# A change to a kernel

A Trainium2 kernel in raw Bass. Each change is traced through the code before it is run; then its result is given, and at the end why.

## The inputs

From the reference program:

~~~python
D_MODEL = 1024
BATCH = 1
SEQ = 1024
DEPTH = 1
DEC_BATCH = 8
DEC_SEQ = 8
PAST_LEN = 4096
PAGE_SIZE = 128
N_HEADS = 8
N_KV = 2
REP = N_HEADS // N_KV
HEAD_DIM = 64
Q_WIDTH = N_HEADS * HEAD_DIM
KV_WIDTH = N_KV * HEAD_DIM
WINDOW = 128
ATT_BLOCK = 128
W_BUF = min(WINDOW, PAST_LEN)
N_BUCKETS = 32
MAX_DISTANCE = 128
C_GROUPS = 4
C_CHUNK = 128
C_WIDTH = 512
C_GDIM = C_WIDTH // C_GROUPS
PLE_DIM = 256
PEER_HEADS = 8
N_KEYS = 128
N_EXPERTS = N_KEYS * N_KEYS
PEER_TOPK = 16
PEER_DKEY = 256
PEER_DHALF = PEER_DKEY // 2
PEER_BLOCK = 128
IN_WIDTH = Q_WIDTH + 2 * KV_WIDTH + 2 * C_WIDTH + 2 * D_MODEL
ALPHA = (2.0 * DEPTH) ** 0.25
BETA = (8.0 * DEPTH) ** -0.25
LN_EPS = 1e-5
NEG = -1e30
kernel_name = 'hybrid_swa_sink_gmlp_peer_step'
_drawn_inputs = setup_inputs
def setup_inputs(seed: int = 0) -> dict:
    key = jax.random.key(seed)
    ks = list(jax.random.split(key, 28))
    def nrm(shape, scale):
        return jax.random.normal(ks.pop(), shape, jnp.float32) * scale
    L = DEPTH
    return {
        'x_prompt': nrm((BATCH, SEQ, D_MODEL), 1.0),
        'x_sample': nrm((DEC_BATCH, DEC_SEQ, D_MODEL), 1.0),
        'cache_k_win': nrm((L, DEC_BATCH, W_BUF, N_KV, HEAD_DIM), 1.0),
        'cache_v_win': nrm((L, DEC_BATCH, W_BUF, N_KV, HEAD_DIM), 1.0),
        'p_prompt': nrm((L, BATCH, SEQ, PLE_DIM), 1.0),
        'p_sample': nrm((L, DEC_BATCH, DEC_SEQ, PLE_DIM), 1.0),
        'rel_bias_table': nrm((N_BUCKETS, N_HEADS), 0.5),
        'w_in': nrm((L, D_MODEL, IN_WIDTH), D_MODEL ** -0.5),
        'attn_sinks': nrm((L, N_HEADS), 1.0),
        'w_att_out': nrm((L, Q_WIDTH, D_MODEL), Q_WIDTH ** -0.5),
        'c_ln_g': 1.0 + nrm((L, C_WIDTH), 0.05),
        'c_ln_b': nrm((L, C_WIDTH), 0.05),
        'c_ws': nrm((L, C_GROUPS, C_CHUNK, C_CHUNK), C_CHUNK ** -0.5),
        'c_bs': 1.0 + nrm((L, C_GROUPS, C_CHUNK), 0.1),
        'w_chunk_out': nrm((L, C_WIDTH, D_MODEL), C_WIDTH ** -0.5),
        'w_o': nrm((L, D_MODEL, D_MODEL), BETA * D_MODEL ** -0.5),
        'ln1_g': 1.0 + nrm((L, D_MODEL), 0.05),
        'ln1_b': nrm((L, D_MODEL), 0.05),
        'peer_wq': nrm((L, D_MODEL, PEER_HEADS * PEER_DKEY), D_MODEL ** -0.5),
        'peer_subkeys': nrm((L, PEER_HEADS, 2, N_KEYS, PEER_DHALF), PEER_DHALF ** -0.5),
        'peer_u': nrm((L, N_EXPERTS, D_MODEL), D_MODEL ** -0.5),
        'peer_v': nrm((L, N_EXPERTS, D_MODEL), BETA),
        'w_ple_gate': nrm((L, D_MODEL, D_MODEL), D_MODEL ** -0.5),
        'w_ple_proj': nrm((L, PLE_DIM, D_MODEL), BETA * PLE_DIM ** -0.5),
        'ln2_g': 1.0 + nrm((L, D_MODEL), 0.05),
        'ln2_b': nrm((L, D_MODEL), 0.05),
    }
def setup_inputs(seed=0):
    import zlib
    import numpy as np
    out = dict(_drawn_inputs(seed))
    spreads = {}
    factors = {'attn_sinks': 8.0}
    for name, (base, spread) in spreads.items():
        noise = np.random.default_rng([zlib.crc32(name.encode()), seed]).standard_normal(out[name].shape)
        drawn = base * np.exp(spread * noise) if base else spread * noise
        out[name] = __import__('jax').numpy.asarray(drawn.astype(out[name].dtype))
    for name, factor in factors.items():
        out[name] = (out[name] * factor).astype(out[name].dtype)
    return out
~~~

## The kernel

This version passes the check below. Parts that the changes do not touch are left out, as marked.

~~~python
import math
from contextlib import ExitStack
import numpy as np
import concourse.bass as bass
from concourse import mybir
F32 = mybir.dt.float32
F16 = mybir.dt.float16
U32 = mybir.dt.uint32
ALU = mybir.AluOpType
ACT = mybir.ActivationFunctionType
X = mybir.AxisListType.X
P = 128
D = 1024
KT = D // P
PROMPT, SAMPLE = 1024, 64
T = PROMPT + SAMPLE
NB = PROMPT // P
SEQS, NEW = 8, 8
# ... lines 19 to 24 left out
PH, HALVES, KEYS, TOPK = 8, 2, 128, 16
HK = PH * TOPK
GB = 3
FETCH = GB * P
DENSE = T - FETCH
STARTS = [DENSE + b * P for b in range(GB)] + list(range(0, DENSE, P))
LAST = len(STARTS) - 1
ROWS = 8
# ... lines 33 to 36 left out
EPS = 1e-5
# ... lines 38 to 55 left out
class Space:
# ... lines 57 to 60 left out
    def sb(self, name, shape, dt=F32):
        return self.stack.enter_context(self.nc.sbuf_tensor(f"{self.stage}_{name}", shape, dt))
    def psum(self, name, shape, dt=F32):
        return self.stack.enter_context(self.nc.psum_tensor(f"{self.stage}_{name}", shape, dt))
    def sem(self, name):
        self.taken.append(self.nc.alloc_semaphore(f"{self.stage}_{name}"))
        return self.taken[-1]
# ... lines 68 to 73 left out
def layer_norm_stats(dve, src, rows, stats, mv, var_ready, rstd_ready, count, eps=EPS):
    for c, part in enumerate(src):
        dve.bn_stats(stats[:rows, c, :], part)
    dve.drain()
    dve.bn_aggr(mv[:rows, :], stats[:rows, 0:len(src), :])
    dve.drain()
    dve.tensor_scalar(mv[:rows, 1:2], mv[:rows, 1:2], eps, None, ALU.add).then_inc(var_ready, 1)
    dve.wait_ge(rstd_ready, count)
def inverse_deviation(pool, rows, mv, power, rstd, var_ready, rstd_ready, count):
    pool.wait_ge(var_ready, count)
    pool.tensor_tensor(rstd[:rows, :], mv[:rows, 1:2], power[:rows, :], ALU.pow).then_inc(rstd_ready, 1)
def project_stage(nc, a):
    PIECE, SLOTS = W_PIECE, 4
    PIECES = IN_W // PIECE
    with ExitStack() as stack:
# ... lines 89 to 98 left out
        stats, mv, rstd = s.sb("stats", [P, 1, 6]), s.sb("mv", [P, 2]), s.sb("rstd", [P, 1])
        power = s.sb("power", [P, 1])
# ... lines 101 to 107 left out
        const_loaded = s.sem("const_loaded")
# ... lines 109 to 113 left out
        var_ready, rstd_ready = s.sem("var_ready"), s.sem("rstd_ready")
        with nc.Block() as block:
            @block.sync
            def _(sp):
# ... lines 118 to 125 left out
                sp.dma_start(gain[:], a.c_ln_g).then_inc(const_loaded, 16)
                sp.dma_start(shift[:], a.c_ln_b).then_inc(const_loaded, 16)
# ... lines 128 to 212 left out
            def _(dve):
# ... lines 214 to 221 left out
                dve.tensor_tensor(rev[:], ps[0:HEADS, 7, 0:TOEP], outside[:], ALU.add).then_inc(bias_made, 1)
# ... lines 223 to 228 left out
                dve.wait_ge(const_loaded, 32)
# ... lines 230 to 248 left out
def mix_prompt_stage(nc, a):
    RING = 4
    with ExitStack() as stack:
# ... lines 252 to 263 left out
        yt = s.sb("yt", [P, 2, 8, P])
        ps = s.psum("ps", [P, 8, 512])
        const_loaded, ws_ready = s.sem("const_loaded"), s.sem("ws_ready")
        loaded = s.sems("loaded", RING)
# ... lines 268 to 277 left out
        def z_ready(eng, n, ring):
            eng.wait_ge(loaded[ring], (n - ring) * (16 // RING) + (32 if ring == RING - 1 else 16))
        def four(bank):
            return ps[:, bank, :].rearrange("p (j t) -> p j t", j=4)
        with nc.Block() as block:
# ... lines 283 to 285 left out
            def _(sp):
                def load(n):
                    sp.dma_start(za[:, n % RING], a.z[n + 1, :, 0:ZG]).then_inc(loaded[n % RING], 16)
                load(0)
                load(-1)
                for dst, src in ((ident, a.c_ident), (ws, a.wsT), (tril, a.c_tril), (bs, a.bsT), (sink, a.sink_rows),
                                 (bias[:, :, P:2 * P], toeplitz(P))):
                    sp.dma_start(dst[:], src).then_inc(const_loaded, 16)
# ... lines 294 to 297 left out
                for n in range(NB):
# ... lines 299 to 303 left out
                    sp.dma_start(a.yT[:, :, n * P:(n + 1) * P], yt[:, n % 2]).then_inc(y_stored[n % 2], 16)
                sp.dma_start(a.k_prompt, a.z[NB, :, ZKV:ZKV + KVW]).then_inc(const_loaded, 16)
                sp.dma_start(a.v_prompt, a.z[NB, :, ZKV + KVW:ZU]).then_inc(const_loaded, 16)
                sp.wait_ge(const_loaded, 8 * 16)
# ... lines 308 to 310 left out
            def _(pe):
# ... lines 312 to 330 left out
                pe.wait_ge(const_loaded, 6 * 16)
                pe.wait_ge(loaded[RING - 1], 16)
# ... lines 333 to 361 left out
            def _(act):
# ... lines 363 to 373 left out
                def body(n, ring):
# ... lines 375 to 381 left out
                    act.activation(yt[:, slot, 0:4, :], four(4), ACT.Copy).then_inc(ya_read, 1)
# ... lines 383 to 387 left out
            def _(dve):
                dve.wait_ge(const_loaded, 6 * 16)
# ... lines 390 to 405 left out
                def gmlp_and_softmax(n, ring, slot):
# ... lines 407 to 414 left out
                    dve.tensor_copy(yt[:, slot, 4:8, :], four(6)).then_inc(ycT_read, 1)
# ... lines 416 to 434 left out
class SplitWeights:
# ... lines 436 to 438 left out
        self.source, self.first = a.w_merge, first
# ... lines 440 to 442 left out
    def room(self, space):
# ... lines 444 to 446 left out
    def load(self, sp, j):
        if j > 1:
            sp.wait_ge(self.ready, j - 1)
        sp.dma_start(self.piece[:, j % 2], self.source[:, self.first + j * self.PIECE:self.first + (j + 1) * self.PIECE, :]).then_inc(self.loaded[j % 2], 16)
# ... lines 451 to 457 left out
def mix_sample_stage(nc, a, weights):
    S4 = SEQS // 4
    KA = P + NEW
    with ExitStack() as stack:
# ... lines 462 to 479 left out
        yt = s.sb("yt", [P, 8, P])
# ... lines 481 to 485 left out
        with nc.Block() as block:
            @block.sync
            def _(sp):
# ... lines 489 to 499 left out
                for q in range(4):
                    for r in range(REP):
                        row = q * 32 + r * NEW
# ... lines 503 to 514 left out
                sp.dma_start(a.yT[:, :, PROMPT:T], yt[:, :, 0:SAMPLE]).then_inc(outs, 16)
# ... lines 516 to 585 left out
            def _(dve):
# ... lines 587 to 607 left out
                for g in range(CG):
                    cols = slice(g * P, (g + 1) * P)
                    dve.scalar_tensor_tensor(yc[:, cols], ps[0:SAMPLE, 4, cols], bs[:, g:g + 1],
                                             za[0:SAMPLE, ZU + g * P:ZU + (g + 1) * P], ALU.add, ALU.mult)
                dve.drain().then_inc(yc_ready, 1)
                dve.wait_ge(exped, 1)
                dve.tensor_tensor(total[:], total[:], esink[:], ALU.add)
# ... lines 615 to 623 left out
                dve.tensor_copy(yt[:, 4:8, 0:SAMPLE],
# ... lines 625 to 627 left out
def finish_stage(nc, a, weights):
    PIECE = weights.PIECE
    OCTETS = 10
    with ExitStack() as stack:
        s = Space(nc, stack, "finish")
        wh, wl = weights.high, weights.low
        gain, shift, ident = s.sb("gain", [P, D]), s.sb("shift", [P, D]), s.sb("ident", [P, P])
        iota16, sub = s.sb("iota16", [P, TOPK], F16), s.sb("sub", [P, 2 * PH, KEYS])
        wq = s.sb("wq", [P, 2, KT, 4 * P])
        yt, gates, x = s.sb("yt", [P, 2, 8, P]), s.sb("gates", [P, 2 * D]), s.sb("x", [P, 2, D])
        yh, yl = s.sb("yh", [P, 8, P], F16), s.sb("yl", [P, 8, P], F16)
        mh, ml = s.sb("mh", [P, KT, P], F16), s.sb("ml", [P, KT, P], F16)
        t1, t2 = s.sb("t1", [P, D]), s.sb("t2", [P, D])
        x1t, xh, xl = s.sb("x1t", [P, KT, P]), s.sb("xh", [P, KT, P], F16), s.sb("xl", [P, KT, P], F16)
        stats, mv, rstd = s.sb("stats", [P, 2, 6]), s.sb("mv", [P, 2]), s.sb("rstd", [P, 1])
        minus, center, power = s.sb("minus", [P, 1]), s.sb("center", [P, 1]), s.sb("power", [P, 1])
# ... lines 644 to 655 left out
        loaded, gates_loaded, const_loaded = s.sems("loaded", 2), s.sem("gates_loaded"), s.sem("const_loaded")
# ... lines 657 to 659 left out
        o_read, var_ready, center_ready, standard = (s.sem(k) for k in ("o_read", "var_ready", "center_ready", "standard"))
# ... lines 661 to 665 left out
        def picks_by(n):
            return 16 * n + 16 * min(n, GB)
# ... lines 668 to 674 left out
        with nc.Block() as block:
            @block.sync
            def _(sp):
                def load_rows(n):
                    t0 = STARTS[n]
# ... lines 680 to 683 left out
                    sp.dma_start(yt[:, n % 2], a.yT[:, :, t0:t0 + P]).then_inc(loaded[n % 2], 16)
                    sp.dma_start(x[:, n % 2], a.x_rows[t0:t0 + P]).then_inc(loaded[n % 2], 16)
                def load_gates(n):
                    t0 = STARTS[n]
                    if n > 0:
                        sp.wait_ge(t_ready, n)
                    sp.dma_start(gates[:], z_rows[P + t0:P + t0 + P, ZG:ZW]).then_inc(gates_loaded, 16)
# ... lines 691 to 695 left out
                def store_x1(n):
# ... lines 697 to 699 left out
                    sp.dma_start(a.x1[now], x[0:rows, n % 2]).then_inc(x1_stored, 16)
# ... lines 701 to 703 left out
                def store_picks(n):
                    sp.wait_ge(picked, n + 1)
                    if n < GB:
# ... lines 707 to 709 left out
                    else:
                        sp.dma_start(a.picks[n - GB], pick[:].rearrange("p c h k -> p (c h k)")).then_inc(picks_stored, 16)
                load_rows(0)
                load_gates(0)
                for dst, src in ((ident, a.c_ident), (gain, a.ln1_g), (shift, a.ln1_b), (sub, a.subT), (iota16, a.c_iota16)):
                    sp.dma_start(dst[:], src).then_inc(const_loaded, 16)
# ... lines 716 to 720 left out
                def body(n, slot):
                    if n + 2 <= LAST:
# ... lines 723 to 728 left out
                    if n != LAST:
# ... lines 730 to 733 left out
                store_picks(LAST)
                sp.wait_ge(x1_stored, 16 * (LAST + 1))
                sp.wait_ge(xT_stored, 32 * (LAST + 1))
                sp.wait_ge(picks_stored, picks_by(LAST + 1))
            @block.tensor
            def _(pe):
                def product(bank, high, low, k0, kt, low_ready=lambda: None):
                    for c in range(2):
                        for j, (left, w) in enumerate(((high, wh), (high, wl), (low, wh))):
# ... lines 743 to 748 left out
                def transposes(bank, src):
                    for k in range(KT):
# ... lines 751 to 762 left out
                def output(n):
                    pe.wait_ge(mixT_read, n + 1)
                    product(2, mh, ml, WO, KT, lambda: pe.wait_ge(ml_ready, n + 1)).then_inc(o_full, 1)
# ... lines 766 to 769 left out
                def queries(n, j):
# ... lines 771 to 775 left out
                    for t in range(4):
                        for k in range(KT):
                            mm = pe.matmul(ps[:, 4 + j % 2, t * P:(t + 1) * P], wq[:, at % 2, k, t * P:(t + 1) * P], x1t[:, k, :],
                                           start=k == 0, stop=k == KT - 1)
# ... lines 780 to 791 left out
                pe.wait_ge(const_loaded, 80)
# ... lines 793 to 796 left out
                def body(n, slot):
                    more = n != LAST
# ... lines 799 to 812 left out
                    if n + 2 <= LAST:
# ... lines 814 to 816 left out
            def _(act):
                def high_y(n):
# ... lines 819 to 821 left out
                    act.activation(yh[:], yt[:, n % 2], ACT.Copy).then_inc(y_high, 1)
# ... lines 823 to 826 left out
                def standardize(n):
                    act.wait_ge(center_ready, n + 1)
                    act.activation(x[:, n % 2], x[:, n % 2], ACT.Identity, bias=center[:, 0:1], scale=rstd[:, 0:1]).then_inc(standard, 1)
# ... lines 830 to 851 left out
                standardize(0)
                x1_columns(0)
                def body(n, slot):
                    more = n != LAST
# ... lines 856 to 860 left out
                    if n + 2 <= LAST:
# ... lines 862 to 864 left out
                    if more:
                        standardize(n + 1)
# ... lines 867 to 874 left out
                exponentials(LAST)
            @block.gpsimd
            def _(pool):
                pool.memset(power[:], -0.5)
                pool.drain()
                def mix(n):
                    pool.wait_ge(t_ready, n + 1)
                    pool.tensor_tensor(t1[:], t1[:], t2[:], ALU.add).then_inc(mix_ready, 1)
                def normalize(n):
                    pool.wait_ge(var_ready, n + 1)
                    if n > 0:
                        pool.wait_ge(standard, n)
                    pool.tensor_tensor(rstd[:], mv[:, 1:2], power[:], ALU.pow)
                    pool.drain()
                    pool.tensor_tensor(center[:], minus[:], rstd[:], ALU.mult).then_inc(center_ready, 1)
                    pool.wait_ge(standard, n + 1)
                    pool.wait_ge(const_loaded, 80)
                    pool.tensor_tensor(x[:, n % 2], x[:, n % 2], gain[:], ALU.mult)
                    pool.drain()
                    pool.tensor_tensor(x[:, n % 2], x[:, n % 2], shift[:], ALU.add).then_inc(x1_ready, 1)
                def low_y(n):
                    pool.wait_ge(y_high, n + 1)
                    pool.tensor_tensor(yl[:], yt[:, n % 2], yh[:], ALU.subtract).then_inc(y_ready, 1)
# ... lines 898 to 907 left out
                def body(n, slot):
                    if n != LAST:
                        mix(n + 1)
                        if n + 2 <= LAST:
# ... lines 912 to 916 left out
            def _(dve):
                def gated(n):
# ... lines 919 to 922 left out
                    dve.scalar_tensor_tensor(halves(t1[:]), halves(gates[:, 0:D]), 1.0, two(0), ALU.add, ALU.mult)
                    dve.scalar_tensor_tensor(halves(t2[:]), halves(gates[:, D:2 * D]), 1.0, two(2), ALU.add, ALU.mult)
# ... lines 925 to 929 left out
                def residual(n):
                    dve.wait_ge(x_scaled, n + 1)
                    dve.wait_ge(o_full, n + 1)
                    row = x[:, n % 2]
                    dve.scalar_tensor_tensor(halves(row), two(2), 0.5 / SW, halves(row), ALU.mult, ALU.add).then_inc(o_read, 1)
# ... lines 935 to 937 left out
                    dve.bn_stats(stats[:, 0, :], row[:, 0:512])
                    dve.bn_stats(stats[:, 1, :], row[:, 512:1024])
                    dve.drain()
                    dve.bn_aggr(mv[:], stats[:])
                    dve.drain()
                    dve.tensor_scalar(minus[:], mv[:, 0:1], -1.0, None, ALU.mult)
                    dve.tensor_scalar(mv[:, 1:2], mv[:, 1:2], EPS, None, ALU.add)
                    dve.drain().then_inc(var_ready, 1)
# ... lines 946 to 968 left out
                def pairs(n):
                    sides = sv[:].rearrange("p (h c) k -> p h c k", c=2)
                    first, other = sides[:, :, 0], sides[:, :, 1]
                    dve.tensor_tensor(pair[:, :, 0:16], first[:, :, 0:1].broadcast_to([P, PH, 16]), other, ALU.add)
                    dve.tensor_tensor(pair[:, :, 16:72].rearrange("p h (i j) -> p h i j", j=8),
                                      first[:, :, 1:8].unsqueeze(3).broadcast_to([P, PH, 7, 8]),
                                      other[:, :, 0:8].unsqueeze(2).broadcast_to([P, PH, 7, 8]), ALU.add)
                    dve.tensor_tensor(pair[:, :, 72:80], first[:, :, 8:16], other[:, :, 0:1].broadcast_to([P, PH, 8]), ALU.add)
# ... lines 977 to 982 left out
                def look_up(n):
# ... lines 984 to 996 left out
                    dve.tensor_scalar(octet, octet, -1.0, 0.0, ALU.add, ALU.max)
# ... lines 998 to 1000 left out
                    dve.tensor_tensor(twice[:, 0], doubled(octet), doubled(last[:]), ALU.add)
                    dve.tensor_tensor(twice[:, 1], doubled(within), doubled(second[:]), ALU.add)
# ... lines 1003 to 1012 left out
                    for w in (8, 4, 2):
                        dve.tensor_tensor(found[:, :, 0:w], found[:, :, 0:w], found[:, :, w:2 * w], ALU.add)
                        dve.drain()
                    dve.tensor_tensor(pick[:, 0:2].rearrange("p c h k -> p (c h k)"), found[:, :, 0], found[:, :, 1], ALU.add)
                    dve.wait_ge(exp_out, n + 1)
                    dve.tensor_reduce(gsum[:], pick[:, 2], X, ALU.add)
# ... lines 1019 to 1023 left out
                    if n < GB:
                        dve.scalar_tensor_tensor(place_f[:], pick[:, 0].rearrange("p h k -> p (h k)"), float(KEYS),
                                                 pick[:, 1].rearrange("p h k -> p (h k)"), ALU.mult, ALU.add)
# ... lines 1027 to 1032 left out
                dve.wait_ge(const_loaded, 80)
                def body(n, slot):
                    more = n != LAST
# ... lines 1036 to 1047 left out
                    keys(n, 1)
                    keys(n, 2)
                    keys(n, 3)
                    pairs(n)
                in_order(body)
# ... lines 1053 to 1058 stand in the diff
        self.xh, self.xl = s.sb("xh", [P, KT, DENSE], F16), s.sb("xl", [P, KT, DENSE], F16)
# ... lines 1060 to 1074 stand in the diff
    with ExitStack() as stack:
        s = Space(nc, stack, "spread")
        weights.room(s)
        wh, wl = weights.high, weights.low
        ident, iota = s.sb("ident", [P, P]), s.sb("iota", [P, KEYS], F16)
        picks = s.sb("picks", [P, LAST + 1 - GB, 3 * HK])
# ... lines 1081 to 1085 left out
        gbuf = ahead.room[:].rearrange("p (u i t) -> p u i t", u=2, i=KEYS)
        xh, xl = s.sb("xh", [P, 2, KT, P], F16), s.sb("xl", [P, 2, KT, P], F16)
        x1, pt = s.sb("x1", [P, 2, D]), s.sb("pt", [P, 2, 2, P])
        ph, pl = s.sb("ph", [P, 2, P], F16), s.sb("pl", [P, 2, P], F16)
        tg = s.sb("tg", [P, D])
        ps = s.psum("ps", [P, 8, 512])
        const_loaded, loaded = s.sem("const_loaded"), s.sems("loaded", 2)
# ... lines 1093 to 1095 left out
        g_stored = ahead.g_stored
# ... lines 1097 to 1099 left out
        dense = range(GB, LAST + 1)
        batches = [(n, b) for n in dense for b in range((tokens(n).stop - tokens(n).start) // BT)]
        per_unit = UNIT // BT
        units = len(batches) // per_unit
        steps = [(m, part) for m in range(LAST + 1) for part in range(3)]
# ... lines 1105 to 1114 left out
        with nc.Block() as block:
            @block.sync
            def _(sp):
                def load(m):
                    t0, slot = STARTS[m], m % 2
                    now = slice(t0, t0 + P)
# ... lines 1121 to 1126 left out
                    sp.dma_start(x1[:, slot], a.x1[now]).then_inc(loaded[slot], 16)
                sp.dma_start(picks[:], a.picks.rearrange("n p c -> p n c")).then_inc(const_loaded, 16)
                sp.dma_start(ident[:], a.c_ident).then_inc(const_loaded, 16)
                sp.dma_start(iota[:], a.c_iota).then_inc(const_loaded, 16)
                for j in range(weights.PIECES):
                    weights.load(sp, j)
                load(0)
                load(1)
                ahead.load(sp, a)
# ... lines 1136 to 1144 stand in the diff
                            sp.wait_ge(base_ready, m + 1)
                            sp.dma_start(a.base[now], x1[0:now.stop - now.start, m % 2]).then_inc(base_stored, 16)
                            if m + 2 <= LAST:
                                load(m + 2)
                sp.wait_ge(base_stored, 16 * (LAST + 1))
            @block.tensor
            def _(pe):
                def columns(n):
                    i = n - GB
# ... lines 1154 to 1158 left out
                def gating(m, part):
# ... lines 1160 to 1164 left out
                    if part < 2:
                        if m > 0:
                            pe.wait_ge(pp_read, m)
                        for j, (left, w) in enumerate(((xh, wh), (xh, wl), (xl, wh))):
                            for k in range(KT):
                                mm = pe.matmul(ps[:, part, :], left[:, slot, k, :], w[:, WPG + k, part * 512:(part + 1) * 512],
                                               start=j == 0 and k == 0, stop=j == 2 and k == KT - 1)
# ... lines 1172 to 1175 left out
                    for c in range(2):
                        for j, (left, w) in enumerate(((ph, wh), (ph, wl), (pl, wh))):
# ... lines 1178 to 1181 left out
                pe.wait_ge(const_loaded, 48)
                columns(GB)
                for at, (n, b) in enumerate(batches):
# ... lines 1185 to 1195 left out
                    if b == 0 and n != LAST:
# ... lines 1197 to 1200 left out
            def _(act):
                for j in range(weights.PIECES):
                    weights.split_high(act, j)
                def gating(m, part):
                    slot = m % 2
                    if part == 0:
# ... lines 1207 to 1210 left out
                        act.activation(x1[:, slot], x1[:, slot], ACT.Copy, scale=ALPHA).then_inc(x1_scaled, 1)
# ... lines 1212 to 1216 left out
                for at, (n, b) in enumerate(batches):
                    u, r = divmod(at, per_unit)
                    if u > 1 and r == 0:
                        act.wait_ge(g_stored[u % 2], 16 * (u // 2))
                    for q in range(G):
                        act.wait_ge(g_full, at * G + q + 1)
                        act.activation(gbuf[:, u % 2, :, r * BT + QT * q:r * BT + QT * q + QT],
# ... lines 1224 to 1229 left out
            def _(dve):
                def columns(n):
                    i = n - GB
# ... lines 1233 to 1242 left out
                def gating(m, part):
# ... lines 1244 to 1248 left out
                    if part == 2:
# ... lines 1250 to 1252 left out
                        dve.scalar_tensor_tensor(halves(tg[:]), halves(tg[:]), 1.0, ps[:, 0:2, :], ALU.add, ALU.mult)
                        dve.drain()
                        dve.scalar_tensor_tensor(x1[:, m % 2], tg[:], 0.5 / SW, x1[:, m % 2], ALU.mult, ALU.add).then_inc(pp_read, 1)
                        dve.drain().then_inc(base_ready, 1)
                dve.wait_ge(const_loaded, 48)
                late = 0
                for at, (n, b) in enumerate(batches):
# ... lines 1260 to 1278 left out
def experts_stage(nc, a, ahead):
    TURNS = KEYS // ROWS
    CH = DENSE // 2
    RING = 6
    PER = 2 * GB * HK // KEYS
    HALF = GB * HK
    TILES = LAST + 1 - GB
# ... lines 1286 to 1294 stand in the diff
        yg = s.sb("yg", [P, GB, D])
        uh, ul = s.sb("uh", [P, 2, KT, P], F16), s.sb("ul", [P, 2, KT, P], F16)
        vh, vl = s.sb("vh", [P, 2, ROWS, P], F16), s.sb("vl", [P, 2, ROWS, P], F16)
        g, act_a, hf = s.sb("g", [P, 2, DENSE]), s.sb("act_a", [P, 2, DENSE]), s.sb("hf", [P, 2, DENSE])
        hh, hl = s.sb("hh", [P, 2, ROWS, DENSE], F16), s.sb("hl", [P, 2, ROWS, DENSE], F16)
        xg = s.sb("xg", [P, GB, D])
# ... lines 1301 to 1309 stand in the diff
        u_high, u_ready, v_high, v_ready = (s.sem(k) for k in ("u_high", "u_ready", "v_high", "v_ready"))
        a_full, a_read, hf_ready, hh_ready, h_ready = (s.sem(k) for k in ("a_full", "a_read", "hf_ready", "hh_ready", "h_ready"))
        y_full, y_read = s.sem("y_full"), s.sem("y_read")
        dots_done, hs_act = s.sem("dots_done"), s.sem("hs_act")
        gain_loaded, base_loaded = s.sem("gain_loaded"), s.sem("base_loaded")
        row_full, row_read = s.sem("row_full"), s.sem("row_read")
        center_ready, standard, gained = s.sem("center_ready"), s.sem("standard"), s.sem("gained")
        y_ready, y_stored = s.sem("y_ready"), s.sem("y_stored")
        var_ready, rstd_ready = s.sem("var_ready"), s.sem("rstd_ready")
# ... lines 1319 to 1321 left out
        def slice_pair(w):
            b = 4 + 2 * (w % 2)
            return ps[:, b:b + 2, 0:CH]
        def chunks(t):
            return t.rearrange("p (c n) -> p c n", c=2)
# ... lines 1327 to 1332 stand in the diff
            now = tokens(k)
            return now.stop - now.start, fetched[0:now.stop - now.start, k - GB, :]
        with nc.Block() as block:
            @block.sync
            def _(sp):
                def load_u(e):
                    sp.dma_start(ut[:, e % 2], a.uT[e]).then_inc(u_loaded[e % 2], 16)
                def load_g(e):
                    sp.dma_start(g[:, e % 2], a.g[e]).then_inc(g_loaded[e % 2], 16)
# ... lines 1342 to 1371 stand in the diff
                            sp.dma_start(row, a.base[tokens(k)]).then_inc(base_loaded, 16)
                for k in range(LAST + 1):
                    rows, row = row_of(k)
                    t0 = STARTS[k]
                    sp.wait_ge(y_ready, k + 1)
                    prompt = min(rows, PROMPT - t0)
                    sp.dma_start(a.y_prompt[t0:t0 + prompt, :], row[0:prompt]).then_inc(y_stored, 16)
                    if prompt < rows:
                        sp.dma_start(a.y_sample, row[prompt:rows]).then_inc(y_stored, 16)
                sp.wait_ge(y_stored, 16 * (LAST + 2))
            @block.tensor
            def _(pe):
                pe.wait_ge(x_loaded, 32)
                for e in range(KEYS + ROWS):
                    if e < KEYS:
# ... lines 1387 to 1389 left out
                        for c in range(2):
                            for k in range(KT):
                                for j, (w, x) in enumerate(((uh, xh), (uh, xl), (ul, xh))):
                                    mm = pe.matmul(ps[:, 2 * (e % 2) + c, 0:CH], w[:, e % 2, k, :], x[:, k, c * CH:(c + 1) * CH],
                                                   start=k == 0 and j == 0, stop=k == KT - 1 and j == 2)
                        mm.then_inc(a_full, 1)
                    w = e - ROWS
                    if w >= 0:
                        turn = w // ROWS
                        pe.wait_ge(v_ready, w + 1)
                        pe.wait_ge(h_ready, (turn + 1) * ROWS)
                        if w > 1:
                            pe.wait_ge(y_read, w - 1)
                        for c in range(2):
                            for m in range(ROWS):
                                for j, (v, h) in enumerate(((vh, hh), (vh, hl), (vl, hh))):
# ... lines 1406 to 1412 stand in the diff
                    pe.wait_ge(y_read, KEYS)
                    if b > 3:
                        pe.wait_ge(row_read, b - 3)
                    for j in range(KT):
                        mm = pe.transpose(ps[0:rows, 2 * (b % 4) + j // 4, (j % 4) * P:(j % 4 + 1) * P], yt[:, j, now], ident[:])
                    mm.then_inc(row_full, 1)
            @block.scalar
            def _(act):
# ... lines 1421 to 1425 left out
                def high_v(w):
# ... lines 1427 to 1429 left out
                    act.activation(vh[:, w % 2].rearrange("p m t -> p (m t)"), vt[:, w % 2], ACT.Copy, scale=SV).then_inc(v_high, 1)
                def standardize(k):
                    rows, row = row_of(k)
                    act.wait_ge(center_ready, k + 1)
                    act.activation(row, row, ACT.Identity, bias=center[:rows, k % 2:k % 2 + 1],
                                   scale=rstd[:rows, k % 2:k % 2 + 1]).then_inc(standard, 1)
# ... lines 1436 to 1442 stand in the diff
                        act.wait_ge(a_full, e + 1)
                        if e > 1:
                            act.wait_ge(hf_ready, e - 1)
                        act.activation(chunks(act_a[:, e % 2]), pair(e), ACT.Gelu_apprx_tanh, scale=1.0 / SU).then_inc(a_read, 1)
                    if e + 2 < KEYS:
                        high_u(e + 2)
                    if e < KEYS:
                        turn, m = divmod(e, ROWS)
                        act.wait_ge(hf_ready, e + 1)
                        if turn > 1:
                            act.wait_ge(y_full, (turn - 1) * ROWS)
                        act.activation(hh[:, turn % 2, m, :], hf[:, e % 2], ACT.Copy).then_inc(hh_ready, 1)
# ... lines 1455 to 1469 stand in the diff
                    b, k, slot = fetch(q)
                    if q >= RING:
                        pool.wait_ge(fetched_used, q - RING + 1)
                    pool.indirect_dma_start(fetched[:, slot], None, u_rows if q < HALF else v_rows,
                                            bass.IndirectOffsetOnAxis(ap=place[:, b, k:k + 1], axis=0)).then_inc(gathered[slot], 16)
                def shifted(k):
                    rows, row = row_of(k)
                    pool.wait_ge(gained, k + 1)
# ... lines 1478 to 1484 stand in the diff
            @block.vector
            def _(dve):
                def low_u(e):
                    dve.wait_ge(u_high, e + 1)
                    dve.scalar_tensor_tensor(ul[:, e % 2].rearrange("p k t -> p (k t)"), ut[:, e % 2], SU,
                                             uh[:, e % 2].rearrange("p k t -> p (k t)"), ALU.mult, ALU.subtract).then_inc(u_ready, 1)
                def low_v(w):
                    dve.wait_ge(v_high, w + 1)
                    dve.scalar_tensor_tensor(vl[:, w % 2].rearrange("p m t -> p (m t)"), vt[:, w % 2], SV,
                                             vh[:, w % 2].rearrange("p m t -> p (m t)"), ALU.mult, ALU.subtract).then_inc(v_ready, 1)
                def add_slice(w):
                    dve.wait_ge(y_full, w + 1)
                    part = chunks(yt[:, w % ROWS])
                    if w < ROWS:
                        dve.tensor_copy(part, slice_pair(w)).then_inc(y_read, 1)
                    else:
                        dve.tensor_tensor(part, slice_pair(w), part, ALU.add).then_inc(y_read, 1)
                def use(q):
                    b, k, slot = fetch(q)
                    dve.wait_ge(gathered[slot], 16 * (q // RING + 1))
                    if q < HALF:
                        dve.tensor_tensor_reduce(fetched[:, slot], fetched[:, slot], xg[:, b], 1.0, 0.0, ALU.mult, ALU.add,
                                                 dot[:, b, k:k + 1]).then_inc(fetched_used, 1)
                    else:
                        if q >= HALF + GB:
                            dve.wait_ge(fetched_used, q - GB + 1)
                        dve.scalar_tensor_tensor(yg[:, b], fetched[:, slot], hs[:, b, k:k + 1], yg[:, b], ALU.mult,
# ... lines 1512 to 1519 stand in the diff
                        b = k - GB
                        dve.wait_ge(row_full, b + 1)
                        whole = chunks(row)
# ... lines 1523 to 1530 stand in the diff
                    rows, row = row_of(k)
                    dve.wait_ge(standard, k + 1)
# ... lines 1533 to 1551 stand in the diff
                        dve.scalar_tensor_tensor(hf[:, e % 2], g[:, e % 2], SH / SG, act_a[:, e % 2], ALU.mult,
# ... lines 1553 to 1575 stand in the diff
    with ExitStack() as stack:
        weights = SplitWeights(nc, stack, a, "early_w", 0, EARLY, 2)
        mix_sample_stage(nc, a, weights)
        finish_stage(nc, a, weights)
    with ExitStack() as stack:
        ahead = Ahead(nc, stack)
        with ExitStack() as inner:
            spread_stage(nc, a, SplitWeights(nc, inner, a, "late_w", EARLY, LATE, 1), ahead)
        experts_stage(nc, a, ahead)
# ... lines 1585 to 1603 left out
def laid_out(x_prompt, x_sample, cache_k_win, cache_v_win, p_prompt, p_sample, rel_bias_table, w_in, attn_sinks,
             w_att_out, c_ln_g, c_ln_b, c_ws, c_bs, w_chunk_out, w_o, ln1_g, ln1_b, peer_wq, peer_subkeys, peer_u,
             peer_v, w_ple_gate, w_ple_proj, ln2_g, ln2_b):
    def blocks(prompt, sample):
        w = prompt.shape[-1]
        rows = np.zeros(((NB + 1) * P, w), np.float32)
        rows[:PROMPT] = prompt.reshape(PROMPT, w)
        rows[PROMPT:T] = sample.reshape(SAMPLE, w)
# ... lines 1612 to 1614 left out
    def in_blocks(b):
        rows = b.reshape((NB + 1) * P, -1)
        return np.stack([rows[t0:t0 + P] for t0 in STARTS])
    def k_tiles(w):
        return w.reshape(-1, P, w.shape[-1]).transpose(1, 0, 2)
    def rows(v):
        return np.broadcast_to(v.reshape(1, -1), (P, v.size))
# ... lines 1622 to 1631 left out
    return {
        "ws_sample": ws_sample,
        "sink_sample": sink_sample,
        "bs_sample": np.tile(c_bs[0][:, :NEW].T, (SEQS, 1)),
        "x_rows": x.reshape(-1, D),
# ... lines 1637 to 1639 left out
        "w_in": k_tiles(np.concatenate([w[:, q_cols], w[:, QW:]], axis=1)).reshape(P, KT, -1, W_PIECE).transpose(2, 0, 1, 3),
# ... lines 1641 to 1645 left out
        "uT": peer_u[0].reshape(KEYS, KEYS, KT, P).transpose(0, 3, 2, 1),
        "u_rows": peer_u[0],
        "v_rows": peer_v[0],
        "v_slices": peer_v[0].reshape(KEYS // ROWS, ROWS, KEYS, KT, P).transpose(0, 3, 2, 1, 4).reshape(KEYS, KEYS, ROWS * P),
# ... lines 1650 to 1652 left out
        "bsT": c_bs[0].T,
# ... lines 1654 to 1658 left out
OUTPUTS = {
    "y_prompt": (PROMPT, D), "y_sample": (SAMPLE, D), "k_prompt": (P, KVW), "v_prompt": (P, KVW),
    "k_sample": (SEQS, P, KVW), "v_sample": (SEQS, P, KVW), "chunk_v": (SAMPLE, CW),
}
SCRATCH = {
    "rev": ((HEADS, P, TOEP), F32),
    "z": ((NB + 2, P, ZW), F32),
    "yT": ((P, 8, T), F32),
    "xh": ((P, KT, T), F16), "xl": ((P, KT, T), F16),
    "base": ((T, D), F32), "x1": ((T, D), F32), "picks": ((LAST + 1 - GB, P, 3 * HK), F32),
    "g": ((KEYS, KEYS, DENSE), F32),
    "place": ((P, GB, HK), U32), "gate": ((P, GB, HK), F32),
}
SHAPES = {
    "y_prompt": (1, PROMPT, D), "y_sample": (SEQS, NEW, D),
# ... lines 1674 to 1693 left out
~~~

## The check

Each version is built for the chip and then run in the instruction-level simulator with its race detector on. The run must end, and the outputs must be finite and agree with the reference within bounds. A version can fail by a data race, a semaphore race, a deadlock, NaN or inf, wrong values, a read of memory that it has not written, or a refusal by the build. The simulator fills memory that was never written with NaN and refuses most reads of bytes that still belong to an earlier tile.

## Change 1, to the kernel above

~~~diff
--- before.py
+++ after.py
@@ -1053,6 +1053,8 @@
                 choices(range(0, PH))
                 look_up(LAST)
 UNIT = 64
+FIRST = 16
+LAST_UNIT = [(0, FIRST), (FIRST, 64), (64, KEYS)]
 class Ahead:
     def __init__(self, nc, stack):
         s = Space(nc, stack, "ahead")
@@ -1060,15 +1062,25 @@
         self.ut = s.sb("ut", [P, 2, D])
         self.room = s.sb("room", [P, 2 * KEYS * UNIT])
         self.x_loaded, self.u_loaded, self.g_stored = s.sem("x_loaded"), s.sems("u_loaded", 2), s.sems("g_stored", 2)
+        self.g_first = s.sem("g_first")
     def load(self, sp, a):
         sp.dma_start(self.xh[:], a.xh[:, :, 0:DENSE]).then_inc(self.x_loaded, 16)
         sp.dma_start(self.xl[:], a.xl[:, :, 0:DENSE]).then_inc(self.x_loaded, 16)
         for e in range(2):
             sp.dma_start(self.ut[:, e], a.uT[e]).then_inc(self.u_loaded[e], 16)
-    def room_free(self, eng):
+    def store_unit(self, sp, a, u, gbuf):
         units = DENSE // UNIT
-        for q in range(2):
-            eng.wait_ge(self.g_stored[q], 16 * ((units + 1 - q) // 2))
+        t0 = u * UNIT
+        parts = [(0, KEYS)] if u < units - 1 else LAST_UNIT
+        for k, (i0, i1) in enumerate(parts):
+            done = self.g_first if u == units - 1 and k == 0 else self.g_stored[u % 2]
+            sp.dma_start(a.g[i0:i1, :, t0:t0 + UNIT].rearrange("i p t -> p i t"), gbuf[:, u % 2, i0:i1, :]).then_inc(done, 16)
+    def wait_half(self, eng, q):
+        units = DENSE // UNIT
+        stores = (units + 1 - q) // 2 + (len(LAST_UNIT) - 2 if q == (units - 1) % 2 else 0)
+        eng.wait_ge(self.g_stored[q], 16 * stores)
+        if q == (units - 1) % 2:
+            eng.wait_ge(self.g_first, 16)
 def spread_stage(nc, a, weights, ahead):
     BT, QT = 16, 4
     G = BT // QT
@@ -1136,9 +1148,8 @@
                 for at, (n, b) in enumerate(batches):
                     if at % per_unit == per_unit - 1:
                         u = at // per_unit
-                        t0 = u * UNIT
                         sp.wait_ge(unit_done, u + 1)
-                        sp.dma_start(a.g[:, :, t0:t0 + UNIT].rearrange("i p t -> p i t"), gbuf[:, u % 2]).then_inc(g_stored[u % 2], 16)
+                        ahead.store_unit(sp, a, u, gbuf)
                     for m, part in gating_after(at):
                         if part == 2:
                             now = tokens(m)
@@ -1286,9 +1297,9 @@
     with ExitStack() as stack:
         s = Space(nc, stack, "experts")
         xh, xl, ut, room = ahead.xh, ahead.xl, ahead.ut, ahead.room
-        sizes = (KT * DENSE, RING * D, 2 * ROWS * P)
-        starts = [sum(sizes[:i]) for i in range(3)]
-        yt, fetched, vt = (room[:, at:at + size] for at, size in zip(starts, sizes))
+        late = ((DENSE // UNIT) - 1) % 2
+        spans = ((late * KEYS * UNIT, KT * DENSE), ((1 - late) * KEYS * UNIT, RING * D), ((1 - late) * KEYS * UNIT + RING * D, 2 * ROWS * P))
+        yt, fetched, vt = (room[:, at:at + size] for at, size in spans)
         yt = yt.rearrange("p (k n) -> p k n", k=KT)
         fetched = fetched.rearrange("p (r d) -> p r d", r=RING)
         vt = vt.rearrange("p (s n) -> p s n", s=2)
@@ -1301,9 +1312,10 @@
         place, gate = s.sb("place", [P, GB, HK], U32), s.sb("gate", [P, GB, HK])
         dot, hs = s.sb("dot", [P, GB, HK]), s.sb("hs", [P, GB, HK])
         ident = s.sb("ident", [P, P])
-        stats, mv, rstd = s.sb("stats", [P, 2, 6]), s.sb("mv", [P, 2]), s.sb("rstd", [P, 2])
+        stats, mv, rstd = s.sb("stats", [P, 2, 6]), s.sb("mv", [P, 2, 2]), s.sb("rstd", [P, 2])
         center, power = s.sb("center", [P, 2]), s.sb("power", [P, 1])
         ps = s.psum("ps", [P, 8, 512])
+        rows_loaded = s.sem("rows_loaded")
         x_loaded, const_loaded, place_loaded = ahead.x_loaded, s.sem("const_loaded"), s.sem("place_loaded")
         u_loaded, v_loaded, g_loaded = ahead.u_loaded, s.sems("v_loaded", 2), s.sems("g_loaded", 2)
         gathered, fetched_used = s.sems("gathered", RING), s.sem("fetched_used")
@@ -1327,6 +1339,14 @@
         def fetch(q):
             k, b = divmod(q % HALF, GB)
             return b, k, q % RING
+        def paced(e):
+            rise, fall = 3 * min(e, ROWS), 4 * max(0, min(e - KEYS, 4))
+            steady = 2 * HALF - 3 * ROWS - 4 * 4
+            return rise + fall + steady * max(0, min(e - ROWS, KEYS - ROWS)) // (KEYS - ROWS)
+        turnover = min(e for e in range(KEYS) if paced(e) >= HALF)
+        def used_before(e):
+            return HALF if e == turnover else paced(e)
+        drained = KEYS + 4
         def row_of(k):
             if k < GB:
                 return P, yg[:, k, :]
@@ -1342,30 +1362,33 @@
                 def load_v(w):
                     sp.dma_start(vt[:, w % 2], a.v_slices[w]).then_inc(v_loaded[w % 2], 16)
                 sp.dma_start(place[:], a.place).then_inc(place_loaded, 16)
-                sp.dma_start(xg[:], a.x1[DENSE:T].rearrange("(b p) d -> p b d", p=P)).then_inc(const_loaded, 16)
-                ahead.room_free(sp)
+                sp.dma_start(xg[:], a.x1[DENSE:T].rearrange("(b p) d -> p b d", p=P)).then_inc(rows_loaded, 16)
+                sp.wait_ge(ahead.g_first, 16)
                 load_g(0)
                 load_g(1)
                 sp.dma_start(gate[:], a.gate).then_inc(const_loaded, 16)
                 sp.dma_start(ident[:], a.c_ident).then_inc(const_loaded, 16)
                 sp.dma_start(yg[:], a.base[DENSE:T].rearrange("(b p) d -> p b d", p=P)).then_inc(const_loaded, 16)
+                ahead.wait_half(sp, 1 - late)
                 load_v(0)
                 load_v(1)
                 for e in range(KEYS + ROWS):
                     if e + 2 < KEYS:
                         sp.wait_ge(u_ready, e + 1)
                         load_u(e + 2)
+                        if e + 2 == FIRST:
+                            ahead.wait_half(sp, late)
                         sp.wait_ge(hf_ready, e + 1)
                         load_g(e + 2)
                     w = e - ROWS
                     if 0 <= w < KEYS - 2:
                         sp.wait_ge(v_ready, w + 1)
                         load_v(w + 2)
-                    if e == KEYS // 2:
+                    if e == turnover:
                         sp.wait_ge(dots_done, 1)
                         sp.dma_start(xg[:, 0], a.ln2_g).then_inc(gain_loaded, 16)
                         sp.dma_start(xg[:, 1], a.ln2_b).then_inc(gain_loaded, 16)
-                    if e == KEYS:
+                    if e == drained:
                         sp.wait_ge(fetched_used, 2 * HALF)
                         for k in range(GB, LAST + 1):
                             rows, row = row_of(k)
@@ -1406,7 +1429,7 @@
                                     mm = pe.matmul(ps[:, 4 + 2 * (w % 2) + c, 0:CH], v[:, w % 2, m, :], h[:, turn % 2, m, c * CH:(c + 1) * CH],
                                                    start=m == 0 and j == 0, stop=m == ROWS - 1 and j == 2)
                         mm.then_inc(y_full, 1)
-                pe.wait_ge(const_loaded, 64)
+                pe.wait_ge(const_loaded, 48)
                 for b in range(TILES):
                     now = tokens(GB + b)
                     rows = now.stop - now.start
@@ -1436,7 +1459,7 @@
                 high_u(0)
                 high_u(1)
                 for e in range(KEYS + ROWS):
-                    if e == KEYS // 2:
+                    if e == turnover:
                         act.wait_ge(dots_done, 1)
                         act.activation(hs[:], dot[:], ACT.Gelu_apprx_tanh).then_inc(hs_act, 1)
                     if e < KEYS:
@@ -1455,15 +1478,15 @@
                     w = e - ROWS + 1
                     if 0 <= w < KEYS:
                         high_v(w)
-                    if 0 <= e - KEYS - 1 < GB:
-                        standardize(e - KEYS - 1)
+                    if 0 <= e - drained < GB:
+                        standardize(e - drained)
                 for k in range(GB, LAST + 1):
                     standardize(k)
             @block.gpsimd
             def _(pool):
                 pool.memset(power[:], -0.5)
                 pool.wait_ge(place_loaded, 16)
-                ahead.room_free(pool)
+                ahead.wait_half(pool, 1 - late)
                 pool.drain()
                 v_rows, u_rows = a.v_rows, a.u_rows
                 for q in range(2 * HALF):
@@ -1478,7 +1501,7 @@
                     pool.tensor_tensor(row, row, xg[:rows, 1], ALU.add).then_inc(y_ready, 1)
                 for k in range(LAST + 1):
                     rows, row = row_of(k)
-                    inverse_deviation(pool, rows, mv, power, rstd[:, k % 2:k % 2 + 1], var_ready, rstd_ready, k + 1)
+                    inverse_deviation(pool, rows, mv[:, k % 2], power, rstd[:, k % 2:k % 2 + 1], var_ready, rstd_ready, k + 1)
                     if k > 0:
                         shifted(k - 1)
                 shifted(LAST)
@@ -1512,8 +1535,6 @@
                                                  ALU.add).then_inc(fetched_used, 1)
                 def statistics(k):
                     rows, row = row_of(k)
-                    if k >= 2:
-                        dve.wait_ge(standard, k - 1)
                     if k >= GB:
                         if k == GB:
                             dve.wait_ge(base_loaded, 16 * TILES)
@@ -1523,8 +1544,18 @@
                         dve.scalar_tensor_tensor(whole, ps[0:rows, 2 * (b % 4):2 * (b % 4) + 2, :], 1.0 / (SH * SV), whole,
                                                  ALU.mult, ALU.add).then_inc(row_read, 1)
                     dve.drain()
-                    layer_norm_stats(dve, [row[:, 0:512], row[:, 512:1024]], rows, stats, mv, var_ready, rstd_ready, k + 1)
-                    dve.scalar_tensor_tensor(center[:rows, k % 2:k % 2 + 1], mv[:rows, 0:1], -1.0,
+                    dve.bn_stats(stats[:rows, 0, :], row[:, 0:512])
+                    dve.bn_stats(stats[:rows, 1, :], row[:, 512:1024])
+                    dve.drain()
+                    dve.bn_aggr(mv[:rows, k % 2], stats[:rows])
+                    dve.drain()
+                    dve.tensor_scalar(mv[:rows, k % 2, 1:2], mv[:rows, k % 2, 1:2], EPS, None, ALU.add).then_inc(var_ready, 1)
+                def centered(k):
+                    rows, row = row_of(k)
+                    dve.wait_ge(rstd_ready, k + 1)
+                    if k >= 2:
+                        dve.wait_ge(standard, k - 1)
+                    dve.scalar_tensor_tensor(center[:rows, k % 2:k % 2 + 1], mv[:rows, k % 2, 0:1], -1.0,
                                              rstd[:rows, k % 2:k % 2 + 1], ALU.mult, ALU.mult)
                     dve.drain().then_inc(center_ready, 1)
                 def gain_of(k):
@@ -1533,19 +1564,24 @@
                     dve.tensor_tensor(row, row, xg[:rows, 0], ALU.mult).then_inc(gained, 1)
                 low_u(0)
                 low_u(1)
-                dve.wait_ge(const_loaded, 64)
+                dve.wait_ge(rows_loaded, 16)
                 for e in range(KEYS + ROWS):
-                    if e == KEYS // 2:
+                    first, after = used_before(e), used_before(e + 1)
+                    middle = first + (after - first + 1) * 2 // 3
+                    if e == turnover:
                         dve.drain().then_inc(dots_done, 1)
                     if 0 <= e - ROWS - 1 < KEYS:
+                        if e == ROWS + 1:
+                            ahead.wait_half(dve, late)
                         add_slice(e - ROWS - 1)
-                    if e == KEYS // 2:
+                    if e == turnover:
+                        dve.wait_ge(const_loaded, 48)
                         dve.wait_ge(hs_act, 1)
                         dve.tensor_tensor(hs[:], hs[:], gate[:], ALU.mult)
                         dve.drain()
+                    for q in range(first, middle):
+                        use(q)
                     if e < KEYS:
-                        for q in range(e * PER, e * PER + 4):
-                            use(q)
                         turn, m = divmod(e, ROWS)
                         dve.wait_ge(g_loaded[e % 2], 16 * (e // 2 + 1))
                         dve.wait_ge(a_read, e + 1)
@@ -1553,23 +1589,26 @@
                                                  ALU.mult).then_inc(hf_ready, 1)
                     if e + 2 < KEYS:
                         low_u(e + 2)
+                    for q in range(middle, after):
+                        use(q)
                     if e < KEYS:
-                        for q in range(e * PER + 4, e * PER + PER):
-                            use(q)
                         dve.wait_ge(hh_ready, e + 1)
                         dve.tensor_tensor(hl[:, turn % 2, m, :], hf[:, e % 2], hh[:, turn % 2, m, :], ALU.subtract).then_inc(h_ready, 1)
                     if 0 <= e - ROWS + 1 < KEYS:
                         low_v(e - ROWS + 1)
-                    if 0 <= e - KEYS - 1 < GB:
+                    if 0 <= e - drained < GB:
                         dve.wait_ge(gain_loaded, 32)
-                        statistics(e - KEYS - 1)
-                        gain_of(e - KEYS - 1)
+                        statistics(e - drained)
+                        centered(e - drained)
+                        gain_of(e - drained)
                 add_slice(KEYS - 1)
-                for k in range(GB, LAST + 1):
-                    statistics(k)
-                    if k > GB:
-                        gain_of(k - 1)
-                gain_of(LAST)
+                for k in range(GB, LAST + 3):
+                    if k <= LAST:
+                        statistics(k)
+                    if GB <= k - 1 <= LAST:
+                        centered(k - 1)
+                    if GB <= k - 2 <= LAST:
+                        gain_of(k - 2)
 def build(nc, a):
     project_stage(nc, a)
     mix_prompt_stage(nc, a)
~~~

### Trace

1. Hunks in order.
   - Constants: `FIRST = 16`, `LAST_UNIT` cuts the key axis into 0–16, 16–64, 64–128.
   - `Ahead`: new semaphore `g_first`; `room_free` goes; `store_unit` and `wait_half` arrive.
   - `spread_stage`: unit stores go through `store_unit`.
   - `experts_stage` spans: `yt`, `fetched`, `vt` are placed by halves of `room`.
   - `mv` becomes `[P, 2, 2]`; `rows_loaded` is new.
   - `paced`, `turnover`, `used_before`, `drained` are new.
   - SP: `xg` signals `rows_loaded`; `g_first` gates `load_g(0)` and `load_g(1)`; half 1 gates `load_v`; half 0 is awaited at `e + 2 == FIRST`; the turnover and base loads move.
   - PE: the `const_loaded` wait is 48. ACT: turnover and `drained`. Pool: half 1 only, `mv[:, k % 2]`.
   - DVE: statistics are split into `statistics` and `centered`, gathered rows are paced, and the tail has three stages.

2. Sizes. `DENSE` = 1088 − 384 = 704, so there are 11 units (0–10). `STARTS` has 9 entries and `LAST` = 8. `late` = 10 % 2 = 0. `room` has 16384 floats, each half 8192. `yt` takes 0–5632, inside half 0. `fetched` takes 8192–14336 and `vt` 14336–16384. All fit, and the new bytes are only 8 per partition in `mv`.

3. Counts of `g_stored`. Half 0 holds units 0, 2, 4, 6, 8 (five stores) plus unit 10, whose first part goes to `g_first` and other two to `g_stored[0]`: 7 × 16 = 112. `wait_half(0)` computes 12 // 2 + 1 = 7. Half 1 holds units 1, 3, 5, 7, 9; 11 // 2 = 5. The two parts of unit 10 share one semaphore, but the only later wait is for their full sum. ACT's `act.wait_ge(g_stored[u % 2], 16 * (u // 2))` at u = 10 asks 80, before those parts can be issued, because they follow `unit_done`. Counts agree.

4. Who protects the room? `yt` is first written by `add_slice(0)` at e = 9, after `ahead.wait_half(dve, late)`. `fetched` is first written by Pool after `ahead.wait_half(pool, 1 - late)`. `vt` is first written after SP's same wait. Unit 10's remaining stores read half 0 only. No early overwrite of SBUF here.

5. Who protects DRAM `a.g`? `load_g(0)` reads `a.g[0]`, all 704 tokens, hence the slices of every unit 0–10. SP's only new wait ahead of it is `sp.wait_ge(ahead.g_first, 16)`.
   - Unit 10's rows 0–15 are covered by that increment.
   - Units 0, 2, 4, 6, 8: ACT waited `g_stored[0]` ≥ 80 before filling unit 10, and unit 10's store followed `unit_done`. Covered.
   - Units 1, 3, 5, 7: ACT waited `g_stored[1]` ≥ 64 before filling unit 9. Covered.
   - Unit 9, tokens 576–639: its store is the fifth increment of `g_stored[1]`. No unit 11 exists to make ACT wait for 80. The first visible waits for 80 are Pool's and SP's `wait_half` on half 1, and SP's stands after `load_g(0)` and `load_g(1)`.
   The removed `ahead.room_free(sp)` had waited for both halves before these loads.

6. Does queue order close it? Both stores and the load are issued by SP. The Trainium skill's DMA page says that a DMA reading what an earlier DMA wrote must wait on that DMA's completion semaphore, since one queue does not order them. The same page says a semaphore increment is a strongly ordered write behind earlier writes of the same SDMA engine. Unit 9's store and unit 10's first part both have 128 partitions as slowest dimension, so both spray over 16 engines, and `g_first` = 16 may imply in silicon that unit 9 landed. That is inference across semaphores; in the program no wait names unit 9's completion. `base_stored` likewise counts other DMAs. The race detector would have to credit this cross-semaphore order for the access to be clean. An unordered read of tokens 576–639 in key rows 0 and 1 stands as the finding.

7. Later `g` loads. `load_g(2)` onward follow `wait_half(sp, 1 - late)`, so unit 9 is covered. Rows 2–15 lie in `g_first`'s part. At e = 14 half 0 is awaited before `load_g(16)`. Only the first two loads are exposed.

8. Pacing. `steady` = 768 − 24 − 16 = 728. paced(67) = 24 + 357 = 381, paced(68) = 24 + 364 = 388, so `turnover` = 68 and `used_before(68)` = 384 = `HALF`. e = 67 uses 381–383; e = 68 starts at 384 after `hs` is formed and drained. paced(128) = 752 and paced(132) = 768. Every row is used once.

9. Constants. `const_loaded` now gets `gate`, `ident`, `yg`: 48, matching PE and DVE. `xg` has `rows_loaded` ≥ 16 before the first `use`. `yg` is first accumulated at q = 384, behind the 48. `xg[:, 0]` is overwritten after `dots_done`, which follows a drain. These hold.

10. `rstd` after removal of `standard` from `statistics`: could Pool overwrite `rstd[k % 2]` while ACT still reads it for k − 2? Pool runs `shifted(k - 2)` before `inverse_deviation(k)`; that waits `gained` ≥ k − 1, which DVE raises after `standard` ≥ k − 1. Ordered. `center` has its own wait in `centered`. `mv[k % 2]` is rewritten only after `centered(k - 2)` had `rstd_ready` ≥ k − 1 and drained.

11. Deadlock in the tail? At trip 4 `centered(3)` needs Pool past `shifted(1)`, satisfied inside the main loop. At trip 6 `centered(5)` needs `shifted(3)`, fed by `gain_of(3)` at trip 5. At trip 9 `centered(8)` needs `gain_of(6)` from trip 8. Trip 10 runs `gain_of(8)`. At e = 132 SP waits 768 uses, all done by e = 131. The chain moves.

12. Weighing. Arithmetic, SBUF reuse and waits in the normalization hold up. The one access without an explicit completion wait is `load_g(0)` and `load_g(1)` against unit 9's store of `a.g`. The values would probably be right by time, since unit 10 is computed in between, so a data-race report is the likelier failure. The doubt is whether order on SP's queue is credited. The forecast is a data race in DRAM.

Verdict before the run: it fails with a data race (chance of passing: 35 in 100).

### Result

The version passed the check. It also gave the right result on a Trainium2 chip.

## Why change 1 passed

A near version read memory that it had not written, or went out of bounds:

~~~text
RuntimeError: Attempt to read data for sbuf tensor experts_hs (id: 145) accessed memory that's potentially conflicting with
  - spread_pt (line 62, 
~~~

From that version to this one:

~~~diff
--- before.py
+++ after.py
@@ -1340,9 +1340,11 @@
             k, b = divmod(q % HALF, GB)
             return b, k, q % RING
-        def used_before(e):
+        def paced(e):
             rise, fall = 3 * min(e, ROWS), 4 * max(0, min(e - KEYS, 4))
             steady = 2 * HALF - 3 * ROWS - 4 * 4
             return rise + fall + steady * max(0, min(e - ROWS, KEYS - ROWS)) // (KEYS - ROWS)
-        turnover = min(e for e in range(KEYS) if used_before(e) >= HALF)
+        turnover = min(e for e in range(KEYS) if paced(e) >= HALF)
+        def used_before(e):
+            return HALF if e == turnover else paced(e)
         drained = KEYS + 4
         def row_of(k):
~~~

The place where the near version broke is the handover from dot products to weighted rows at `turnover`. With `HALF` = 384, `paced(67)` = 24 + 357 = 381 and `paced(68)` = 24 + 364 = 388, so the pace steps over 384 and `turnover` is 68. In the near version `used_before` was the raw pace. Trip 67 then ran `use(q)` for 381 to 387, and 384 to 387 take the branch that reads `hs[:, b, k:k + 1]`. `hs` is first written only after `dots_done`, which DVE raises at trip 68. That matches the message: a read of `experts_hs` on bytes that still belonged to `spread_pt`.

`return HALF if e == turnover else paced(e)` ends trip 67 at 383 and starts trip 68 at 384, after `dve.wait_ge(hs_act, 1)`, the multiplication by `gate` and a drain.

Unit 9 of `a.g` also holds. Its store and unit 10's first part go out on SP with 128 partitions outermost, so k = 16 for both. The Trainium skill's DMA page says each engine's semaphore increment lands after all its earlier writes. `sp.wait_ge(ahead.g_first, 16)` therefore implies that unit 9 has landed. How the race detector credits this is not shown.

The trace in hindsight. Step 6 led to the wrong forecast. The waits listed in step 5 are right, but step 7's "Only the first two loads are exposed" and the forecast of step 12 repeat step 6's mistake. Step 6 wrote that `g_first` = 16 "may imply in silicon that unit 9 landed", then dropped it because "no wait names unit 9's completion". It assumed that only a wait on the first store's own semaphore counts. Its facts already closed the question: both stores use all 16 engines, and all 16 increments of the later store are awaited; on each engine that increment is strongly ordered behind unit 9's writes. The page's rule against relying on a shared queue concerns a second DMA issued without such a wait, and here there is one.

Step 8 had the right numbers, 381, 388 and 384, and closed the handover correctly. It did not say that the raw pace would have put four weighted rows in trip 67, and step 12 passed over it.

To carry over. When work is paced by integer division across a phase change, compute the count on both sides of the boundary and check that no second-phase item falls before its operand is written. Before calling a read unordered against an earlier store, check whether the program waits for the full semaphore count of a later store on the same queue that covers every engine the earlier one used.
